# Transformer block with two gated feed-forward layers and a two-branch token mixer

A Trainium2 kernel in Tile, and a series of changes to it. Each change is traced through the code, then its result is given.

The kernel runs a feed-forward layer, a token mixer, a second feed-forward layer and a gated, normalized output on 256 rows of width 2048. In the weight matmuls each operand is split into a high and a low float32r part, and TensorE accumulates three of the four cross products in PSUM banks of 512 columns. In the feed-forward layers part of the contraction is done by a seven-product scheme: `product` fills the four banks of the next group while the current group runs its plain weight pairs. `next_weights` emits weight loads and splits a few entries ahead from the list `order`, and generators in `lanes` emit side work one step after each plain pair. Program order fixes which value each access means, and semaphores derived from those accesses order the engines and the DMAs.

## The inputs

The reference program's inputs, by name, type and shape:

~~~text
x: float32 [1, 256, 2048]
p: float32 [1, 1, 256, 256]
ffn1_norm: float32 [1, 2048]
ffn1_w_gu: float32 [1, 2048, 11264]
ffn1_w_down: float32 [1, 5632, 2048]
mix_norm: float32 [1, 2048]
w_in: float32 [1, 2048, 7184]
dn_conv: float32 [1, 4, 3072]
dn_a_log: float32 [1, 8]
dn_dt_bias: float32 [1, 8]
dn_out_norm: float32 [1, 128]
w_out: float32 [1, 2048, 2048]
ffn2_norm: float32 [1, 2048]
ffn2_w_gu: float32 [1, 2048, 11264]
ffn2_w_down: float32 [1, 5632, 2048]
ple_norm: float32 [1, 2048]
ple_w_gate: float32 [1, 2048, 2048]
ple_w_proj: float32 [1, 256, 2048]
final_norm: float32 [2048]
~~~

## The kernel

This version passes the check below. Parts that the changes do not touch are left out, as marked.

~~~python
from contextlib import ExitStack
import numpy as np
import concourse.bass as bass
import concourse.tile as tile
from concourse import mybir
from concourse._compat import with_exitstack
from concourse.masks import make_identity
F32 = mybir.dt.float32
F32R = mybir.dt.float32r
AF = mybir.ActivationFunctionType
ALU = mybir.AluOpType
AX = mybir.AxisListType
P = 128
T = 256
D = 2048
DFF = 5632
NB = 512
KD = D // P
KF = DFF // P
H = 8
LEAD = 2
PARTS = ((0, 3), (3, 7), (7, 11))
NS = 4
NS_DOWN = tuple(3 if i1 - i0 == 4 else 2 for i0, i1 in PARTS)
W_IN_ORDER = (2, 0, 4, 3, 1, 5, 8, 10, 12, 9, 11, 13, 6, 7)
NS_BEHIND = 2
PLAIN = {"1": 2, "2": 1}
EPS = 1e-6
QSCALE = P ** -0.5
@with_exitstack
def block_kernel(ctx, tc, a, out):
    nc = tc.nc
    PSUM = bass.MemoryType.PSUM
    cp = ctx.enter_context(tc.tile_pool(name="cp", bufs=1))
    wp = ctx.enter_context(tc.tile_pool(name="wp", bufs=1))
    act = ctx.enter_context(tc.tile_pool(name="act", bufs=1))
    sm = ctx.enter_context(tc.tile_pool(name="sm", bufs=1))
    ps = ctx.enter_context(tc.tile_pool(name="ps", bufs=1, space=PSUM))
    def mm_ps(name):
        return ps.tile([P, NB], F32, tag="mm", name=name, bufs=4)
    def mx_ps(name):
        return ps.tile([P, NB], F32, tag="mx", name=name, bufs=4)
    lanes = Lanes(4)
    dr = ctx.enter_context(tc.tile_pool(name="dr", bufs=1, space=bass.MemoryType.DRAM))
    def weight_pair(src, pool=wp, bufs=3, parts=1):
        raw = wp.tile([P, 2, NB], F32, tag="raw", name="raw", bufs=4)
        hi = pool.tile([P, 2, NB], F32R, tag="whi", name="whi", bufs=bufs)
        lo = pool.tile([P, 2, NB], F32R, tag="wlo", name="wlo", bufs=bufs)
        for i in range(parts):
            j = slice(2 * i // parts, 2 * (i + 1) // parts)
            nc.sync.dma_start(out=raw[:, j, :], in_=src[:, j, :])
        for i in range(parts):
            j = slice(2 * i // parts, 2 * (i + 1) // parts)
            nc.scalar.copy(hi[:, j, :], raw[:, j, :])
            nc.vector.tensor_tensor(out=lo[:, j, :], in0=raw[:, j, :], in1=hi[:, j, :], op=ALU.subtract)
        return hi, lo
    order, split, done = [], [], [0, 0]
    def next_weights():
        ahead = max(1, min(LEAD, done[1] // 2))
        while done[0] < len(order):
            kind, src = order[done[0]]
            if kind != "load" and sum(k == kind for k, _ in split) > (ahead if kind == "pair" else 1):
                break
            done[0] += 1
            if kind == "load":
                src()
            elif kind == "sum":
                split.append((kind, next(src.sums)))
            else:
                split.append((kind, weight_pair(src, parts=2 if not done[1] and not split else 1)))
        done[1] += 1
        return split.pop(0)[1]
    def accumulate(outs, xs, nk):
        for g in range(nk // 2):
            whi, wlo = next_weights()
# ... lines 76 to 84 left out
            lanes.step()
    def products(ps_t, t, xs, ws, n):
        for g, (whi, wlo) in enumerate(ws):
            for j in range(2):
                k = 2 * g + j
                xh, xl = xs(k)
                c = slice(t * P, (t + 1) * P)
                nc.tensor.matmul(ps_t, xh[:, c], whi[:, j, n], start=k == 0, stop=False)
                nc.tensor.matmul(ps_t, xh[:, c], wlo[:, j, n], start=False, stop=False)
                nc.tensor.matmul(ps_t, xl[:, c], whi[:, j, n], start=False, stop=k == 2 * len(ws) - 1)
    zero = act.tile([P, NB], F32, tag="junk", name="zero", bufs=1)
# ... lines 96 to 99 left out
    fill = sm.tile([P, 64], F32, tag="fill", name="fill")
    nc.gpsimd.memset(fill, 0.0)
    gains = cp.tile([P, 4, KD], F32, tag="gains", name="gains")
    nc.scalar.dma_start(out=gains, in_=a["gains"])
    h = act.tile([P, 2, D], F32, tag="h", name="h")
    ident = cp.tile([P, P], F32, tag="ident", name="ident")
    make_identity(nc, ident)
    mhalf = cp.tile([P, 2 * H], F32, tag="mhalf", name="mhalf")
    nc.vector.memset(mhalf, -0.5)
    warm = cp.tile([P, 16], F32, tag="warm", name="warm")
    nc.scalar.copy(warm, mhalf)
    def new_nT():
        hi = [act.tile([P, 4, T], F32R, tag="nTh", name="nTh", bufs=4) for _ in range(4)]
        lo = [act.tile([P, 4, T], F32R, tag="nTl", name="nTl", bufs=4) for _ in range(4)]
        return hi, lo
    def picker(hi, lo):
        return lambda k: (hi[k // 4][:, k % 4, :], lo[k // 4][:, k % 4, :])
    def split_scaled(hi, lo, src, gain):
        nc.scalar.activation(hi, src, AF.Copy, scale=gain)
        nc.vector.scalar_tensor_tensor(out=lo, in0=src, scalar=gain, in1=hi.bitcast(F32),
                                       op0=ALU.mult, op1=ALU.subtract)
    def transposed(src, dst=None):
        scr = dr.tile([P, 2, 4, P], F32, tag="scr", name="scr", bufs=2)
        tmp = [act.tile([P, 4, P], F32, tag="nat", name="tb", bufs=4) for _ in range(2)]
# ... lines 124 to 130 left out
        if dst is None:
            dst = [act.tile([P, 4, P], F32, tag="nat", name="tT", bufs=4) for _ in range(2)]
# ... lines 133 to 141 left out
        return dst
    def norm_block_behind(nT, which, j, tmp):
        hi, lo = nT
        yield
        tT = tmp()
        yield from transposed(lambda t: h[:, t, block(j)], tT)
        for kk in range(4):
            split_scaled(*(n[j][:, kk, :].rearrange("p (t q y) -> p (t q) y", t=2, q=4) for n in (hi, lo)),
                         tT[:, :, :, 32 * kk:32 * kk + 32].rearrange("p t q y -> p (t q) y"),
                         gains[:, which, 4 * j + kk:4 * j + kk + 1])
            if kk == 1:
                yield
    def norm_block(nT, which, j, tmp, new=mx_ps):
        if j < 3:
            lanes.add(0, norm_block_behind(nT, which, j, tmp))
# ... lines 157 to 169 left out
    def sumsq(stat, t, c, col):
        n = c.stop - c.start
        junk = act.tile([P, NB], F32, tag="junk", name="junk", bufs=1)
        nc.scalar.activation(junk[:, 0:n], h[:, t, c], AF.Square, accum_out=stat[:, t, col:col + 1])
    def block(j):
        return slice(j * NB, (j + 1) * NB)
    def new_stat():
        st = sm.tile([P, 2, 5], F32, tag="stat", name="stat", bufs=2)
        nc.vector.memset(st, 0.0)
        return st
    def rstd(stat, t=None):
        st, n = (stat, 2) if t is None else (stat[:, t:t + 1, :], 1)
        r = sm.tile([P, n], F32, tag="rstd", name="rstd", bufs=2)
        nc.vector.tensor_reduce(out=r, in_=st, axis=AX.X, op=ALU.add)
        nc.vector.tensor_scalar(out=r, in0=r, scalar1=1.0 / D, scalar2=EPS, op0=ALU.mult, op1=ALU.add)
        r2 = sm.tile([P, n], F32, tag="rstd2", name="rstd2", bufs=2)
        nc.gpsimd.tensor_tensor(out=r2, in0=r, in1=mhalf[:, 0:n], op=ALU.pow)
        return r2
    current, sides = [None], {}
    class Group:
        def __init__(self, kind, part, src, quarters, ns, bank, nb=0):
            self.kind, self.part, self.src, self.ns, self.nb, self.bank = kind, part, src, ns, nb, bank
            self.quarters, self.raw, self.first = quarters, {}, False
            self.last = part == len(PARTS) - 1
            self.banks = self.follower = None
            self.plain = [(b, g) for b in range(2) for g in range(ns, len(src[0]))]
            if kind == "dn" and nb == 0:
                self.plain.sort(key=lambda x: x[1] >= len(src[0]) - 2)
            elif kind == "behind":
                self.plain.sort(key=lambda x: x[1] // 2)
            self.sums = self.all_sums()
        def new_banks(self):
            new = mx_ps if self.bank else mm_ps
            self.banks = [new(x) for x in (("d0", "d1") * 2 if self.kind == "dn" else ("g0", "g1", "u0", "u1"))]
        def load(self, j, b):
            self.raw[j, b] = raw = current[0].tile([P, NS, NB], F32, tag=self.home[j, b], name="R")[:, 0:self.ns]
            self.queue.dma_start(out=raw, in_=self.quarters[b][j])
        def loads(self, last=None):
            free = [last.home[q] for q in ((0, 1), (1, 0), (1, 1), (0, 0))] if last else ["R0", "R1", "R2", "R3"]
            self.queue = nc.gpsimd if last else nc.sync
            use = (0, 0), (0, 1), (1, 1), (1, 0)
            self.home = dict(zip(use, free))
            return [("load", lambda q=q: self.load(*q)) for q in use]
        def all_sums(self):
            fp = current[0]
            def halved(j, b):
                w = self.raw[j, b]
                hi = fp.tile([P, NS, NB], F32R, tag="shi", name="shi", bufs=2)[:, 0:self.ns]
                lo = fp.tile([P, NS, NB], F32R, tag="slo", name="slo", bufs=2)[:, 0:self.ns]
                keep(nc.scalar.copy(hi, w))
                nc.vector.tensor_tensor(out=lo, in0=w, in1=hi, op=ALU.subtract)
                return hi, lo
            def keep(ins):
                return tc.keep_in_program_order(ins) if self.first == "2" else ins
            def add(x, y):
                keep(nc.vector.tensor_tensor(out=self.raw[x], in0=self.raw[x], in1=self.raw[y], op=ALU.add))
            def add_loaded(x, y):
                if self.first:
                    return add(x, y)
                nc.gpsimd.dma_start(out=self.raw[x], in_=self.quarters[y[1]][y[0]], accum_op=ALU.add)
            for i, q in enumerate(((0, 0), (0, 0), (0, 0), (0, 1), (1, 0), (1, 1), (0, 0))):
                ws = halved(*q)
                if i == 0:
                    add((0, 0), (0, 1))
                    add_loaded((0, 1), (1, 1))
                elif i == 1:
                    add((0, 0), (1, 1))
                elif i == 2:
                    add_loaded((0, 0), (1, 0))
                yield ws
        def product(self, i):
            if i == 0:
                self.new_banks()
            c11, c21, c12, c22 = self.banks
            out = (c11, c12, c21, c22, c11, c12, c21)[i]
            whi, wlo = next_weights()
            for g in range(self.ns):
                xh, xl = sides[self.kind](i, g)
                st, sp = i < 4 and g == 0, i < 4 and g == self.ns - 1
                nc.tensor.matmul(out, xh, whi[:, g, :], start=st, stop=False, skip_group_check=True)
                nc.tensor.matmul(out, xh, wlo[:, g, :], start=False, stop=False, skip_group_check=True)
                nc.tensor.matmul(out, xl, whi[:, g, :], start=False, stop=sp, skip_group_check=True)
            def add(out, x, op):
                part = act.tile([P, NB], F32, tag="nat", name="part", bufs=4)
                nc.scalar.copy(part, x)
                nc.vector.tensor_tensor(out=out, in0=out, in1=part, op=op)
            if i == 2:
                add(c21, c11, ALU.add)
                add(c12, c21, ALU.subtract)
            elif i == 3:
                add(c21, c22, ALU.subtract)
                add(c22, c12, ALU.add)
    def plan(n):
        def sources(name, blk):
            q, pairs = a[name + "q"][blk], a[name][blk]
            return [q[:, :, g, :].rearrange("j p n -> p j n") for g in range(q.shape[2])] + \
                [pairs[g] for g in range(pairs.shape[0])], q
        groups = []
        for p, (i0, i1) in enumerate(PARTS):
            for i in range(i0, i1):
                plain = PLAIN[n]
                if i < plain:
                    src = [([a[f"w_gu{n}0"][2 * i + b][g] for g in range(KD // 2)], None) for b in range(2)]
                else:
                    src = [sources("w_gu" + n, 2 * (i - plain) + b) for b in range(2)]
                groups.append(Group("gu", p, [x[0] for x in src], [x[1] for x in src], NS if i >= plain else 0,
                                    len(groups) % 2))
            for nb in (0, 2):
                src = [sources(f"w_down{n}{p}", nb + b) for b in range(2)]
                groups.append(Group("dn", p, [x[0] for x in src], [x[1] for x in src], NS_DOWN[p], len(groups) % 2, nb))
        if n == "2":
            src = [sources("w_behind", b) for b in range(2)]
            groups.append(Group("behind", len(PARTS), [x[0] for x in src], [x[1] for x in src], NS_BEHIND,
                                len(groups) % 2))
        if n == "1":
            groups[0].plain.sort(key=lambda x: x[1])
        made, carried = [], []
        for i, group in enumerate(groups):
            group.follower = follower = groups[i + 1] if i + 1 < len(groups) else None
            after = groups[i + 2] if i + 2 < len(groups) else None
            n_plain = len(group.plain)
            at, loads, carried = [], {0: carried}, []
            if follower is not None and follower.ns:
                first = 8 if not group.ns else 4 if follower.kind == "behind" else \
                    1 if group.kind == follower.kind else 2
                at = [min(first + j, n_plain - 1) for j in range(7)]
                if not group.ns:
                    follower.first = n
                    loads.setdefault(max(at[0] - 5, 0), []).extend(follower.loads())
                if after is not None and after.ns:
                    *three, last = after.loads(follower)
                    for x, one in zip((4, 5, 6), three):
                        loads.setdefault(at[x], []).append(one)
                    carried = [last]
            todo = []
            for j, (b, g) in enumerate(group.plain):
                todo.append(("plain", (b, g)))
                order.append(("pair", group.src[b][g]))
                if group.kind == "behind" and g == KD // 2 - 1:
                    order.append(("pair", a["w_pp"][b]))
                for x in range(7):
                    if at and at[x] == j:
                        todo.append(("seventh", x))
                        order.append(("sum", follower))
                order.extend(loads.get(j, []))
            made.append((group, todo))
        return made
    ffn_plan = {"1": plan("1")}
    order += [("pair", a["w_in"][blk][g]) for blk in W_IN_ORDER for g in range(KD // 2)]
    order += [("pair", a["w_out"][nb][g]) for nb in range(4) for g in range(KD // 2)]
    ffn_plan["2"] = plan("2")
    order += [("pair", a["w_pg"][2][g]) for g in range(KD // 2)] + [("pair", a["w_pp"][2])]
    order.append(("pair", a["w_pp"][3]))
    def halves(kind, his, los, ns, wait=0):
        for _ in range(wait):
            yield
        fp = current[0]
        sh = fp.tile([P, NS, 2, 2, P], F32R, tag="Sh", name="Sh")
        sl = fp.tile([P, NS, 2, 2, P], F32R, tag="Sl", name="Sl")
        def side(i, g):
            if i in (0, 4, 6):
                k, t = 2 * (g % 2) + (i > 0), i // 6
                c = slice(t * P, (t + 1) * P)
                return his[g // 2][:, k, c], los[g // 2][:, k, c]
            j, t = {1: (1, 1), 2: (0, 0), 3: (0, 1), 5: (1, 0)}[i]
            return sh[:, g, j, t, :], sl[:, g, j, t, :]
        sides[kind] = side
        for g0 in range(0, ns, 2):
            n = min(2, ns - g0)
            hi, lo = his[g0 // 2], los[g0 // 2]
            keep = lambda ins: ins
            if g0 and n == 1:
                keep = tc.keep_in_program_order
                yield
            if n == 2:
                x = fp.tile([P, 2 * NB], F32, tag="sil", name="S")
            else:
                x = act.tile([P, NB], F32, tag="nat", name="S", bufs=4)
            keep(nc.vector.tensor_tensor(out=x, in0=hi[:, 0:2 * n].bitcast(F32).rearrange("p k x -> p (k x)"),
                                         in1=lo[:, 0:2 * n].bitcast(F32).rearrange("p k x -> p (k x)"), op=ALU.add))
            xv = x.rearrange("p (g j t y) -> p g j t y", g=n, j=2, t=2)
            a11, a12, a21, a22 = (xv[:, :, j, t, :] for t in range(2) for j in range(2))
            for o, y, z, op in ((a22, a21, a22, ALU.subtract), (a21, a21, a11, ALU.subtract),
                                (a11, a22, a11, ALU.subtract), (a12, a11, a12, ALU.add)):
                nc.vector.tensor_tensor(out=o, in0=y, in1=z, op=op)
            sx = [y[:, g0:g0 + n].rearrange("p g j t y -> p (g j t y)") for y in (sh, sl)]
            nc.scalar.copy(sx[0], x)
            nc.vector.tensor_tensor(out=sx[1], in0=x, in1=sx[0], op=ALU.subtract)
            yield
    def ffn(n, nT, r, scale, next_norm, stat):
        xs = picker(*nT)
        late = callable(r)
        with tc.tile_pool(name="ffn", bufs=1) as fp:
            hTh, hTl = [], []
            def down_input(u, sil, th, tl, last):
                queue, keep = (nc.sync, lambda x: x) if last else (nc.scalar, tc.keep_in_program_order)
                for t in range(2):
                    nc.vector.scalar_tensor_tensor(out=sil[:, t, :], in0=u[t], scalar=r[:, t:t + 1], in1=sil[:, t, :],
                                                   op0=ALU.mult, op1=ALU.mult)
                yield
                tb = fp.tile([P, 4, 2, P], F32, tag="tT", name="tb")
                for t in range(2):
                    nc.vector.transpose(tb[:, :, t].rearrange("p c (j x) -> p c j x", j=4),
                                        sil[:, t, :].rearrange("p (j c x) -> p c j x", j=4, c=4))
                if not last:
                    yield
                scr = dr.tile([P, 4, 2, P], F32, tag="scr2", name="scr2", bufs=2)
                keep(queue.dma_start(out=scr, in_=tb))
                for _ in range(2):
                    yield
                tT = fp.tile([P, 4, 2, P], F32, tag="tT", name="tT")
                for c in range(4):
                    keep(queue.dma_start(out=tT[32 * c:32 * c + 32].rearrange("x q t i -> x q (t i)"),
                                         in_=scr[:, c].rearrange("(q x) t i -> x q (t i)", q=4)))
                for _ in range(last or 8):
                    yield
                for t in range(2):
                    hi, lo = (x[:, :, t * P:(t + 1) * P].rearrange("p j (q y) -> p q j y", q=4) for x in (th, tl))
                    tv = tT[:, :, t].rearrange("p q (j y) -> p q j y", j=4)
                    keep(nc.scalar.copy(hi, tv))
                    keep(nc.vector.tensor_tensor(out=lo, in0=tv, in1=hi, op=ALU.subtract))
            def gated(g):
                sil = fp.tile([P, 2, NB], F32, tag="sil", name="sil")
                for t in range(2):
                    nc.scalar.activation(sil[:, t, :], g[t], AF.Silu, scale=r[:, t:t + 1])
                return sil
            nxt = None
            current[0] = fp
            lanes.add(1, halves("gu", *nT, NS, 6 if late else 0))
            for group, todo in ffn_plan[n]:
                if group.kind == "behind":
                    break
                dn = group.kind == "dn"
                i0 = PARTS[group.part][0]
                if dn and group.nb and not group.last:
                    lanes.add(1, halves("gu", *nT, NS))
                elif dn and group.nb and group.follower:
                    lanes.add(1, halves("behind", *nxt, NS_BEHIND, 4))
                elif not dn and group.follower.kind == "dn":
                    lanes.add(1, halves("dn", hTh[i0:], hTl[i0:], NS_DOWN[group.part]))
                if dn and group.last and nxt is None:
                    nxt = new_nT()
                if group.banks is None:
                    group.new_banks()
                for kind, one in todo:
                    if kind == "seventh":
                        group.follower.product(one)
                        continue
                    b, g = one
                    whi, wlo = next_weights()
                    for j in range(2):
                        k = 2 * g + j
                        xh, xl = picker(hTh, hTl)(2 * PARTS[group.part][0] * 2 + k) if dn else xs(k)
                        st, sp = not group.ns and k == 0, k == 2 * len(group.src[b]) - 1
                        for t in range(2):
                            c = slice(t * P, (t + 1) * P)
                            out = group.banks[2 * b + t]
                            nc.tensor.matmul(out, xh[:, c], whi[:, j, :], start=st, stop=False, skip_group_check=True)
                            nc.tensor.matmul(out, xh[:, c], wlo[:, j, :], start=False, stop=False, skip_group_check=True)
                            nc.tensor.matmul(out, xl[:, c], whi[:, j, :], start=False, stop=sp, skip_group_check=True)
                    lanes.step()
                    if g < len(group.src[b]) - 1:
                        continue
                    outs = group.banks[2 * b:2 * b + 2]
                    if dn:
                        nb = group.nb + b
                        for t in range(2):
                            hb = h[:, t, block(nb)]
                            nc.vector.scalar_tensor_tensor(out=hb, in0=outs[t], scalar=scale, in1=hb,
                                                           op0=ALU.mult, op1=ALU.add)
                            if group.last:
                                sumsq(stat, t, block(nb), nb)
                        if group.last:
                            norm_block(nxt, next_norm, nb, lambda: fp.tile([P, 2, 4, P], F32, tag="tT", name="tT"),
                                       mm_ps if group.follower or n == "2" else mx_ps)
                            lanes.advance(0)
                    elif b == 0:
                        if not late:
                            sil = gated(outs)
                    else:
                        if late:
                            r = r()
                            sil = gated(group.banks[0:2])
                            late = False
                        th = fp.tile([P, 4, T], F32R, tag="hTh", name="hTh", bufs=max(i1 - i0 for i0, i1 in PARTS))
                        tl = fp.tile([P, 4, T], F32R, tag="hTl", name="hTl", bufs=max(i1 - i0 for i0, i1 in PARTS))
                        hTh.append(th)
                        hTl.append(tl)
                        i0, i1 = PARTS[group.part]
                        last = (3 if i1 - i0 == 4 else 2) if len(hTh) == i1 else 0
                        gen = down_input(outs, sil, th, tl, last)
                        next(gen)
                        lanes.finish(0)
                        lanes.add(0, gen)
                        if last:
                            lanes.advance(0)
        return nxt
    nT = new_nT()
    def load_x(k0):
        xp = act.tile([P, 2, T], F32, tag="nat", name="xT", bufs=4)
        if k0 == 0:
            nc.sync.dma_start(out=xp[:, 0, :], in_=a["xT"][:, 0, :])
            nc.scalar.dma_start(out=xp[:, 1, :], in_=a["xT"][:, 1, :])
        else:
            nc.sync.dma_start(out=xp, in_=a["xT"][:, k0:k0 + 2, :])
        for k in (k0, k0 + 1):
            split_scaled(nT[0][k // 4][:, k % 4, :], nT[1][k // 4][:, k % 4, :], xp[:, k - k0, :],
                         gains[:, 0, k:k + 1])
    stat = new_stat()
    r_first = []
    def first_loads():
        todo = [(t, j) for t in range(2) for j in range(4)]
        xs_at = {2 * k - 1 if k < 4 else k + 3: 2 * k for k in range(1, KD // 2)}
        for i in range(1, 16):
            if i in xs_at:
                load_x(xs_at[i])
            if 5 <= i < 13:
                t, j = todo[i - 5]
                nc.sync.dma_start(out=h[:, t, block(j)], in_=a["x"][t * P:(t + 1) * P, block(j)])
            if 7 <= i < 15:
                t, j = todo[i - 7]
                sumsq(stat, t, block(j), j)
            yield
        r_first.append(rstd(stat))
    load_x(0)
    lanes.add(0, first_loads())
    def r1():
        lanes.drain()
        return r_first[0]
    stat2 = new_stat()
    nT = ffn("1", nT, r1, 0.5, 1, stat2)
    stat = stat2
    r = rstd(stat)
# ... lines 503 to 509 left out
    with tc.tile_pool(name="fin", bufs=1) as fp:
        fg = fp.tile([P, D], F32, tag="fg", name="fg")
        nc.scalar.dma_start(out=fg, in_=a["final_norm"].broadcast_to([P, D]))
        ph = fp.tile([P, 2, T], F32R, tag="ph", name="ph")
        pl = fp.tile([P, 2, T], F32R, tag="pl", name="pl")
        def split_p():
            pT = act.tile([P, 2, T], F32, tag="nat", name="pT", bufs=4)
            nc.sync.dma_start(out=pT, in_=a["pT"])
            for _ in range(3):
                yield
            nc.scalar.copy(ph, pT)
            nc.vector.tensor_tensor(out=pl, in0=pT, in1=ph, op=ALU.subtract)
        lanes.add(2, split_p())
        stat = new_stat()
        hf = fp.tile([P, 2, D], F32, tag="hf", name="hf")
        xs = picker(*nT)
        def gated(e, gt, c, t, col):
            n = c.stop - c.start
            s = act.tile([P, NB], F32, tag="nat", name="sg", bufs=4)[:, 0:n]
            nc.scalar.activation(s, gt, AF.Sigmoid, scale=r[:, t:t + 1])
            nc.vector.tensor_tensor(out=s, in0=e, in1=s, op=ALU.mult)
            nc.vector.tensor_tensor(out=h[:, t, c], in0=h[:, t, c], in1=s, op=ALU.add)
            sumsq(stat, t, c, col)
            nc.vector.tensor_tensor(out=hf[:, t, c], in0=h[:, t, c], in1=fg[:, c], op=ALU.mult)
        def embed(new):
            e = [new("e") for _ in range(2)]
            accumulate(e, lambda k: (ph[:, k, :], pl[:, k, :]), 2)
            return e
# ... lines 538 to 577 left out
    def __init__(self, n):
        self.q = [[] for _ in range(n)]
    def add(self, lane, gen):
        self.q[lane].append(gen)
    def advance(self, lane):
        if self.q[lane]:
            try:
                next(self.q[lane][0])
            except StopIteration:
                self.q[lane].pop(0)
    def step(self):
        for lane in range(len(self.q)):
            self.advance(lane)
    def finish(self, lane):
        while self.q[lane]:
            self.advance(lane)
    def drain(self):
        while any(self.q):
            self.step()
def mixer(tc, nc, a, act, mm_ps, mx_ps, accumulate, picker, new_nT, norm_block, sumsq, block, lanes, transposed,
# ... lines 598 to 600 left out
    CONV, CHAIN, STICK, SYSTEM = 0, 1, 2, 3
    blocks = list(W_IN_ORDER)
    with tc.tile_pool(name="mix", bufs=1) as mp, \
            tc.tile_pool(name="dram", bufs=1, space=bass.MemoryType.DRAM) as dp:
        one = mp.tile([P, 1], F32, tag="one", name="one")
        nc.gpsimd.memset(one, 1.0)
        tri = mp.tile([P, P], F32, tag="tri", name="tri")
# ... lines 608 to 611 left out
        conv = mp.tile([P, 3 * H, 4], F32, tag="conv", name="conv")
        nc.scalar.dma_start(out=conv, in_=a["conv"])
        onorm = mp.tile([P, P], F32, tag="onorm", name="onorm")
        nc.scalar.dma_start(out=onorm, in_=a["dn_out_norm"].broadcast_to([P, P]))
        alog = mp.tile([P, H], F32, tag="alog", name="alog")
        nc.scalar.dma_start(out=alog, in_=a["a_log"].broadcast_to([P, H]))
        dtb = mp.tile([P, H], F32, tag="dtb", name="dtb")
        nc.scalar.dma_start(out=dtb, in_=a["dt_bias"].broadcast_to([P, H]))
        Z = mp.tile([P, H, P], F32, tag="Z", name="Z")
        nc.gpsimd.memset(Z, 0.0)
        X = mp.tile([P, H, C64], F32, tag="X", name="X")
        nc.gpsimd.memset(X, 0.0)
        def natural(blk):
            assert blk == blocks.pop(0)
            o = [mm_ps("pj") for _ in range(2)]
            accumulate(o, xs, KD)
            return o
        def to_sbuf(o, dst=None):
            res = []
            for t in range(2):
                s = dst[t] if dst else act.tile([P, NB], F32, tag="nat", name="nat", bufs=4)
                nc.scalar.activation(s, o[t], AF.Copy, scale=r[:, t:t + 1])
                res.append(s)
            return res
        def transpose_pair(nat, pr):
            tr = mx_ps("tr_p")
            for q in range(2):
                for t in range(2):
                    nc.tensor.transpose(tr[:, q * T + t * P:q * T + (t + 1) * P],
                                        nat[t][:, (2 * pr + q) * P:(2 * pr + q + 1) * P], ident)
            return tr
        def transpose4(name, src):
            tr = mx_ps(name)
            for c in range(4):
                nc.tensor.transpose(tr[:, c * P:(c + 1) * P], src(c), ident)
            return tr
        def bc(x):
            return x.rearrange("p (c o) -> p c o", o=1).broadcast_to([P, 4, P])
        def v3(x):
            return x.rearrange("p (c e) -> p c e", c=4)
        def s2(name):
            return mp.tile([P, NB], F32, tag="s2", name=name, bufs=4)
        def w4(name, dt=F32):
            return mp.tile([P, 4 * T], dt, tag="w4", name=name, bufs=6)
        def small(name):
            return mp.tile([P, 2, H], F32, tag=name, name=name)
        xa, beta, nbeta, g, tmp = small("xa"), small("beta"), small("nbeta"), small("g"), small("tmp")
        sB, eG, eT = small("sB"), small("eG"), small("eT")
        cs = mp.tile([P, 3, 2, H], F32, tag="cs", name="cs")
        gc, g1, g2 = cs[:, 0], cs[:, 1], cs[:, 2]
        decayed = []
        def decay_and_beta():
            wab = mp.tile([P, KD, 16], F32, tag="sol", name="wabr")
# ... lines 665 to 667 left out
            wpads = [mp.tile([P, 4, P], F32R, tag="s2", name="wpad", bufs=4) for _ in range(2)]
# ... lines 669 to 691 left out
            ab = mp.tile([P, 2, 16], F32, tag="ab", name="ab")
# ... lines 693 to 702 left out
            ea = mp.tile([P, H], F32, tag="ea", name="ea")
# ... lines 704 to 729 left out
        fill = mp.tile([P, 88], F32, tag="fill", name="fill")
        nc.gpsimd.memset(fill, 0.0)
        knq = [[mp.tile([P, 4, 2, P], F32, tag="kq", name="knq", bufs=4) for _ in range(2)] for _ in range(2)]
        kdec = [mp.tile([P, NB], F32, tag="kd", name="kdec", bufs=2) for _ in range(2)]
        vn_ = [w4("v").rearrange("p (t x) -> p t x", t=2) for _ in range(2)]
        rq = [mp.tile([P, 8], F32, tag="rq", name="rq", bufs=2) for _ in range(2)]
        ready = [0, 0]
        def rnorm(tr, ss, t):
            for c in range(4):
                junk = act.tile([P, NB], F32, tag="junk", name="junk", bufs=1)
                nc.scalar.activation(junk[:, 0:P], tr[:, c * P:(c + 1) * P], AF.Square,
                                     accum_out=ss[:, t * 4 + c:t * 4 + c + 1])
        def inv_sqrt(ss, dst):
            nc.vector.tensor_scalar(out=dst, in0=ss, scalar1=EPS, scalar2=None, op0=ALU.add)
            nc.gpsimd.tensor_tensor(out=dst, in0=dst, in1=mhalf[:, 0:8], op=ALU.pow)
        def conv_silu(nat, part, hg):
            y = mp.tile([P, 4 * T + P], F32, tag="cT", name="cT", bufs=4)[:, 0:4 * T]
# ... lines 747 to 773 left out
            else:
                ss = mp.tile([P, 8], F32, tag="ss", name="ss", bufs=2)
# ... lines 776 to 795 left out
        def dn_block(part, hg):
            nat = to_sbuf(natural(2 * part + hg))
            lanes.add(CONV, conv_silu(nat, part, hg))
        o_nat = [mp.tile([P, 2, NB], F32, tag="onat", name="onat", bufs=2) for _ in range(2)]
        systems, solved, chain_done = {}, [False, False], [False, False]
        def system(hg):
# ... lines 802 to 819 left out
            AT = w4("AT").rearrange("p (t c i) -> p t c i", t=2, c=4)
# ... lines 821 to 834 left out
            N = dec.rearrange("p t c i -> p (t c) i")
            sc = dp.tile([H, 4, 32, 32], F32, tag="sc", name="sc", bufs=2)
# ... lines 837 to 841 left out
            L = mp.tile([P, 4 * T], F32, tag="lt", name="L")
            nc.sync.dma_start(out=L, in_=sc.rearrange("x b j i -> (x b) (j i)")
                              .rearrange("q (o n) -> q o n", o=1).broadcast_to([32, 4, 1024]))
            sol = mp.tile([P, 8, 32], F32, tag="sol", name="sol")
# ... lines 846 to 849 left out
        def chain(hg):
# ... lines 851 to 857 left out
            for i in range(1, 32):
                pm = mp.tile([P, 8, 32], F32, tag="pm", name="pm")
# ... lines 860 to 864 left out
            sc2 = dp.tile([H, 4, 32, 32], F32, tag="sc2", name="sc2", bufs=2)
# ... lines 866 to 906 left out
            def each(pst, lhs, rhs):
                for c in range(4):
                    cc = slice(c * P, (c + 1) * P)
                    nc.tensor.matmul(pst[:, cc], lhs(c), rhs[:, cc], start=True, stop=True)
# ... lines 911 to 917 left out
            S = s2("S")
# ... lines 919 to 925 left out
            R = s2("R")
# ... lines 927 to 940 left out
            coef = mp.tile([P, 8], F32, tag="coef", name="coef", bufs=2)
# ... lines 942 to 960 left out
        def sb_transposed(nat, dst, part, hg):
            if part == 0:
                parts = yield from transposed(lambda t: nat[t])
                qv = dst.rearrange("p (c t q y) -> p t q c y", c=4, t=2, q=4)
                for t in range(2):
                    nc.scalar.copy(qv[:, t], parts[t].rearrange("p q (c y) -> p q c y", c=4))
            else:
                yield from transposed(lambda t: nat[t], dst.rearrange("p (t q x) -> p t q x", t=2, q=4))
            sb_ready[hg] += 1
        def sb_block(part, hg):
            full = mp.tile([P, 4 * T], F32, tag="sb", name="sb", bufs=6)
            o = natural(8 + 2 * part + hg)
            (sq, sk, sv)[part].append(full)
            if part < 2:
                lanes.add(CONV, sb_transposed(to_sbuf(o), full, part, hg))
            else:
                to_sbuf(o, [full[:, t * NB:(t + 1) * NB] for t in range(2)])
                sb_ready[hg] += 1
        sbT = ([], [])
        def stick_a(hd):
# ... lines 981 to 986 left out
            st = mp.tile([P, 3, P + T], F32, tag="cT", name="st", bufs=4)
# ... lines 988 to 1000 left out
            return st
        def stick_b(st):
            at = mx_ps("at")
            for b in range(3):
                nc.tensor.transpose(at[:, b * P:(b + 1) * P], st[:, 0, b * P:(b + 1) * P], ident)
            nc.scalar.copy(st[:, 1], at[:, 0:P + T])
        def stick_c(hd, st):
            hg, c = hd // 4, hd % 4
            aT = st[:, 1]
            o = mx_ps("so")
            nc.tensor.matmul(o[:, 0:T], sv[hg][:, c * P:(c + 1) * P], aT[:, 0:T], start=True, stop=False)
            nc.tensor.matmul(o[:, P:T], sv[hg][:, NB + c * P:NB + (c + 1) * P], aT[:, T:T + P], start=False, stop=True)
            hi, lo = sbT[0][hg][:, c, :], sbT[1][hg][:, c, :]
            nc.scalar.copy(hi, o[:, 0:T])
            nc.vector.tensor_tensor(out=lo, in0=o[:, 0:T], in1=hi, op=ALU.subtract)
        def stick():
            while not chain_done[0] or 1 not in systems:
                yield
            for part in range(2):
                sbT[part].append(mp.tile([P, 4, T], F32R, tag="kq", name="sbT", bufs=4))
# ... lines 1021 to 1034 left out
        def gate(y, hg):
# ... lines 1036 to 1039 left out
            yT = mp.tile([P, 4 * T + P], F32, tag="cT", name="yT", bufs=4)[:, 0:4 * T] \
                .rearrange("p (t q x) -> p t q x", t=2, q=4)
            yield from transposed(lambda t: y[t], yT)
            if hg == 0:
                th, tl = (mp.tile([P, 4 * T], F32R, tag="sb", name="dnT", bufs=6)
                          .rearrange("p (c x) -> p c x", c=4) for _ in range(2))
            else:
                th, tl = (mp.tile([P, 4, T], F32R, tag="kq", name="dnT", bufs=4) for _ in range(2))
# ... lines 1048 to 1064 left out
        for hg in range(2):
            zp = natural(6 + hg)
            y = [act.tile([P, NB], F32, tag="nat", name="zg", bufs=4) for _ in range(2)]
# ... lines 1068 to 1071 left out
        def pick(k):
            oT, hg = ((dnT, 0), (sbT, 0), (sbT, 1), (dnT, 1))[k // 4]
            while len(oT[0]) <= hg or oT is sbT and lanes.q[STICK]:
                lanes.step()
            return oT[0][hg][:, k % 4, :], oT[1][hg][:, k % 4, :]
        for nb in range(4):
# ... lines 1078 to 1083 left out
            norm_block(nxt, 2, nb, lambda: mp.tile([P, 4 * T + P], F32, tag="cT", name="tT", bufs=4)[:, 0:4 * T]
                       .rearrange("p (t q x) -> p t q x", t=2, q=4))
    return nxt
def _blocks(w, cols=NB):
    k, n = w.shape
    return np.ascontiguousarray(w.reshape(k // 256, 2, P, n // cols, cols).transpose(3, 0, 2, 1, 4))
def _parted(m, name, b, ns):
    m[name + "q"] = np.ascontiguousarray(b[:, :ns].transpose(0, 3, 2, 1, 4))
    m[name] = np.ascontiguousarray(b[:, ns:])
def _layout(i):
# ... lines 1094 to 1100 left out
    for n in "12":
        b = _blocks(f[f"ffn{n}_w_gu"][0])
        nb = DFF // NB
        b = np.stack([b[:nb], b[nb:]], axis=1).reshape(b.shape)
        m[f"w_gu{n}0"] = np.ascontiguousarray(b[:2 * PLAIN[n]])
        _parted(m, f"w_gu{n}", b[2 * PLAIN[n]:], NS)
        b = _blocks(f[f"ffn{n}_w_down"][0])
        for p, (i0, i1) in enumerate(PARTS):
            _parted(m, f"w_down{n}{p}", b[:, 2 * i0:2 * i1], NS_DOWN[p])
    _parted(m, "w_behind", _blocks(f["ple_w_gate"][0])[0:2], NS_BEHIND)
    w = f["w_in"][0]
# ... lines 1112 to 1125 left out
def kernel(**inputs):
    import concourse.bacc as _bacc
    from concourse.bass_utils import run_bass_kernel_spmd as _run
    nc = _bacc.Bacc("TRN2", target_bir_lowering=False, num_devices=1, dynamic_dma_scratch_size=4096)
    arrays, aps = {}, {}
    for name, v in _layout(inputs).items():
        arrays[f"in_{name}"] = v
        aps[name] = nc.dram_tensor(f"in_{name}", v.shape, mybir.dt.from_np(v.dtype), kind="ExternalInput").ap()
    out = nc.dram_tensor("out_dram", (T, D), F32, kind="ExternalOutput").ap()
    with tile.TileContext(nc) as tc:
        block_kernel(tc, aps, out)
    r = _run(nc, [arrays], core_ids=[0])
    return r.results[0]["out_dram"].reshape(1, T, D)
~~~

## The check

Each version is built for the chip and then run in the instruction-level simulator with its race detector on. The run must end, and the outputs must be finite and agree with the reference within bounds. A version can fail by a data race (a PSUM bank conflict among them), a semaphore race, a deadlock, NaN or inf, wrong values, a read of memory that it has not written, or a refusal by the build. The simulator fills memory that was never written with NaN and refuses most reads of bytes that still belong to an earlier tile. Tile gives a tile its slot at its first write; tiles of one tag take their slots in the order in which the code first writes them, while other ready work may be reordered; a deadlock over slots is found when the kernel is built.

## Change 1, to the kernel above

~~~diff
--- before.py
+++ after.py
@@ -21,7 +21,7 @@
 LEAD = 2
 PARTS = ((0, 3), (3, 7), (7, 11))
 NS = 4
-NS_DOWN = tuple(3 if i1 - i0 == 4 else 2 for i0, i1 in PARTS)
+NS_DOWN = (2, 4, 3)
 W_IN_ORDER = (2, 0, 4, 3, 1, 5, 8, 10, 12, 9, 11, 13, 6, 7)
 NS_BEHIND = 2
 PLAIN = {"1": 2, "2": 1}
@@ -276,7 +276,8 @@
                                     len(groups) % 2))
             for nb in (0, 2):
                 src = [sources(f"w_down{n}{p}", nb + b) for b in range(2)]
-                groups.append(Group("dn", p, [x[0] for x in src], [x[1] for x in src], NS_DOWN[p], len(groups) % 2, nb))
+                groups.append(Group("dn", p, [x[0] for x in src], [x[1] for x in src], NS_DOWN[p],
+                                    len(groups) % 2, nb))
         if n == "2":
             src = [sources("w_behind", b) for b in range(2)]
             groups.append(Group("behind", len(PARTS), [x[0] for x in src], [x[1] for x in src], NS_BEHIND,
@@ -320,20 +321,28 @@
     ffn_plan["2"] = plan("2")
     order += [("pair", a["w_pg"][2][g]) for g in range(KD // 2)] + [("pair", a["w_pp"][2])]
     order.append(("pair", a["w_pp"][3]))
-    def halves(kind, his, los, ns, wait=0):
-        for _ in range(wait):
-            yield
-        fp = current[0]
-        sh = fp.tile([P, NS, 2, 2, P], F32R, tag="Sh", name="Sh")
-        sl = fp.tile([P, NS, 2, 2, P], F32R, tag="Sl", name="Sl")
+    def new_sides(kind, his, los):
+        sh, sl = [current[0].tile([P, 4, NS, P], F32R, tag=x, name=x) for x in ("Sh", "Sl")]
         def side(i, g):
             if i in (0, 4, 6):
                 k, t = 2 * (g % 2) + (i > 0), i // 6
                 c = slice(t * P, (t + 1) * P)
                 return his[g // 2][:, k, c], los[g // 2][:, k, c]
-            j, t = {1: (1, 1), 2: (0, 0), 3: (0, 1), 5: (1, 0)}[i]
-            return sh[:, g, j, t, :], sl[:, g, j, t, :]
+            jt = {1: 3, 2: 0, 3: 1, 5: 2}[i]
+            return sh[:, jt, g, :], sl[:, jt, g, :]
         sides[kind] = side
+        return sh, sl
+    def kept_sides(his, los, copy):
+        yield
+        both = new_sides("gu", his, los)
+        for jt in (3, 0, 1, 2):
+            for i in range(2):
+                nc.sync.dma_start(out=both[i][:, jt].bitcast(F32), in_=copy[:, i, jt])
+    def halves(kind, his, los, ns, wait=0, copy=None):
+        for _ in range(wait):
+            yield
+        fp = current[0]
+        both = new_sides(kind, his, los)
         for g0 in range(0, ns, 2):
             n = min(2, ns - g0)
             hi, lo = his[g0 // 2], los[g0 // 2]
@@ -352,10 +361,16 @@
             for o, y, z, op in ((a22, a21, a22, ALU.subtract), (a21, a21, a11, ALU.subtract),
                                 (a11, a22, a11, ALU.subtract), (a12, a11, a12, ALU.add)):
                 nc.vector.tensor_tensor(out=o, in0=y, in1=z, op=op)
-            sx = [y[:, g0:g0 + n].rearrange("p g j t y -> p (g j t y)") for y in (sh, sl)]
-            nc.scalar.copy(sx[0], x)
-            nc.vector.tensor_tensor(out=sx[1], in0=x, in1=sx[0], op=ALU.subtract)
-            yield
+            xs = x.rearrange("p (g c y) -> p c g y", g=n, c=4)
+            sx = [y[:, :, g0:g0 + n, :] for y in both]
+            nc.scalar.copy(sx[0], xs)
+            nc.vector.tensor_tensor(out=sx[1], in0=xs, in1=sx[0], op=ALU.subtract)
+            yield
+        if copy is not None:
+            for _ in range(4):
+                yield
+            for i in range(2):
+                nc.sync.dma_start(out=copy[:, i], in_=both[i].bitcast(F32))
     def ffn(n, nT, r, scale, next_norm, stat):
         xs = picker(*nT)
         late = callable(r)
@@ -395,14 +410,15 @@
                 return sil
             nxt = None
             current[0] = fp
-            lanes.add(1, halves("gu", *nT, NS, 6 if late else 0))
+            copy = dr.tile([P, 2, 4, NS, P], F32, tag="sides", name="sides", bufs=2)
+            lanes.add(1, halves("gu", *nT, NS, 6 if late else 0, copy))
             for group, todo in ffn_plan[n]:
                 if group.kind == "behind":
                     break
                 dn = group.kind == "dn"
                 i0 = PARTS[group.part][0]
                 if dn and group.nb and not group.last:
-                    lanes.add(1, halves("gu", *nT, NS))
+                    lanes.add(1, kept_sides(*nT, copy))
                 elif dn and group.nb and group.follower:
                     lanes.add(1, halves("behind", *nxt, NS_BEHIND, 4))
                 elif not dn and group.follower.kind == "dn":
~~~

The change sets `NS_DOWN` to (2, 4, 3), reorders the `Sh` and `Sl` layout, and saves the first "gu" sides in a DRAM tile that `kept_sides` reloads for later parts. Two things are to be checked: whether the last `down_input` of each part writes `th` and `tl` before a plain pair reads them, and whether `kept_sides` restores from `copy` what `side` expects before `product` reads it.

Part 1 holds blocks 3 to 6, so its `dn` groups have 8 weight pairs, and with `NS_DOWN` of 4 the plain ones are g = 4 to 7. For `nb` 0 the sort on `x[1] >= len(src[0]) - 2` gives (0,4), (0,5), (1,4), (1,5), (0,6), so the fifth pair reads `hTh[6]`. That block's `down_input` has `last` 3. `lanes.advance(0)` brings it to the first of two yields; the steps after pairs 1 to 4 take the second yield and three of `range(last or 8)`; the step after pair 5 emits `nc.scalar.copy(hi, tv)`.

`lanes.step()` stands behind the matmuls, so pair 5 reads `hTh[6]` before its first write. Of four `hTh` slots, blocks 3 to 5 hold three and the fourth last belonged to part 0. The read meets that older tile's bytes; a chip would multiply stale values.

`copy` is stored and reloaded under the same `jt` and g indices, within the first group and by the second step of a `dn` group. Product 1, after pair 4, finds its sides: this place holds.

Verdict: it reads memory that it has not written, or goes out of bounds.

Result: the version read memory that it had not written, or went out of bounds.

~~~text
RuntimeError: Attempt to read data for sbuf tensor hTh_3011 (id: 535) accessed memory that's potentially conflicting with
  - hTh_1241 (line 470, id: 233)
~~~

## Change 2, to the kernel above

~~~diff
--- before.py
+++ after.py
@@ -249,16 +249,13 @@
                 nc.tensor.matmul(out, xh, whi[:, g, :], start=st, stop=False, skip_group_check=True)
                 nc.tensor.matmul(out, xh, wlo[:, g, :], start=False, stop=False, skip_group_check=True)
                 nc.tensor.matmul(out, xl, whi[:, g, :], start=False, stop=sp, skip_group_check=True)
-            def add(out, x, op):
+            if i < 2:
+                nc.scalar.copy((c11, c22)[i], out)
+            elif i < 4:
                 part = act.tile([P, NB], F32, tag="nat", name="part", bufs=4)
-                nc.scalar.copy(part, x)
-                nc.vector.tensor_tensor(out=out, in0=out, in1=part, op=op)
-            if i == 2:
-                add(c21, c11, ALU.add)
-                add(c12, c21, ALU.subtract)
-            elif i == 3:
-                add(c21, c22, ALU.subtract)
-                add(c22, c12, ALU.add)
+                nc.scalar.copy(part, c21)
+                x = (c12, c22)[i - 2]
+                nc.vector.tensor_tensor(out=x, in0=x, in1=part, op=ALU.subtract)
     def plan(n):
         def sources(name, blk):
             q, pairs = a[name + "q"][blk], a[name][blk]
@@ -349,7 +346,7 @@
                                          in1=lo[:, 0:2 * n].bitcast(F32).rearrange("p k x -> p (k x)"), op=ALU.add))
             xv = x.rearrange("p (g j t y) -> p g j t y", g=n, j=2, t=2)
             a11, a12, a21, a22 = (xv[:, :, j, t, :] for t in range(2) for j in range(2))
-            for o, y, z, op in ((a22, a21, a22, ALU.subtract), (a21, a21, a11, ALU.subtract),
+            for o, y, z, op in ((a22, a21, a22, ALU.subtract), (a21, a11, a21, ALU.subtract),
                                 (a11, a22, a11, ALU.subtract), (a12, a11, a12, ALU.add)):
                 nc.vector.tensor_tensor(out=o, in0=y, in1=z, op=op)
             sx = [y[:, g0:g0 + n].rearrange("p g j t y -> p (g j t y)") for y in (sh, sl)]
@@ -374,14 +371,14 @@
                 if not last:
                     yield
                 scr = dr.tile([P, 4, 2, P], F32, tag="scr2", name="scr2", bufs=2)
-                keep(queue.dma_start(out=scr, in_=tb))
-                for _ in range(2):
+                for q in range(4):
+                    keep(queue.dma_start(out=scr[:, q].rearrange("(c x) t i -> x c (t i)", c=4),
+                                         in_=tb[32 * q:32 * q + 32].rearrange("x c t i -> x c (t i)")))
+                for _ in range(2 if last else 4):
                     yield
                 tT = fp.tile([P, 4, 2, P], F32, tag="tT", name="tT")
-                for c in range(4):
-                    keep(queue.dma_start(out=tT[32 * c:32 * c + 32].rearrange("x q t i -> x q (t i)"),
-                                         in_=scr[:, c].rearrange("(q x) t i -> x q (t i)", q=4)))
-                for _ in range(last or 8):
+                keep(nc.sync.dma_start(out=tT, in_=scr))
+                for _ in range(last or 6):
                     yield
                 for t in range(2):
                     hi, lo = (x[:, :, t * P:(t + 1) * P].rearrange("p j (q y) -> p q j y", q=4) for x in (th, tl))
~~~

The change replaces the bank additions in `product` with copies and subtractions, reverses the `a21` subtraction in `halves`, and moves the reordering of `scr` from its read to its write. Two things are to be checked: whether `c11`, `c12`, `c21` and `c22` each hold their intended sums after the seven products, and whether `tT` receives the same elements as before through `scr`.

Call the products P0 to P6. `out` is still `(c11, c12, c21, c22, c11, c12, c21)[i]`, and `st` is still true at g = 0 for i < 4. Product 0 fills `c11`, which is copied onto itself; P4 joins it, and that bank is right. Product 1 fills `c12` and is copied to `c22`. Product 2 starts `c21` afresh, so `c21` holds P2 alone and `c12` becomes P1 - P2. Product 3 goes to `c22` with a start flag and overwrites the copied P1; the subtraction leaves P3 - P2.

With `a21` now A11 - A21, the scheme needs P1 - P0 - P2 + P5 in `c12`, P0 + P2 + P3 + P6 in `c21` and P1 - P0 - P2 - P3 in `c22`. `c12` lacks -P0, `c21` lacks P0 + P3, and `c22` has P3 with the wrong sign and neither P1 nor P0.

For `scr`, row 32c + x, column q now receives `tb` row 32q + x, column c, and `tT` copies it straight. The old read made the same exchange, so `tT` is unchanged. Three of four banks carry wrong sums into the output.

Verdict: it gives wrong values.

Result: the version gave wrong values.

~~~text
output 0 (1, 256, 2048): relative error 1.239e+00 (under 2e-2 is asked for); farthest at (0, 178, 734): -69.98343658447266 for 80.31978607177734
~~~

## Change 3, to the kernel above

~~~diff
--- before.py
+++ after.py
@@ -241,11 +241,15 @@
             if i == 0:
                 self.new_banks()
             c11, c21, c12, c22 = self.banks
-            out = (c11, c12, c21, c22, c11, c12, c21)[i]
+            out = (c21, c12, c21, c21, c11, c12, c21)[i]
             whi, wlo = next_weights()
+            if i == 0 and self.first == "2":
+                for x in (c11, c22):
+                    nc.tensor.matmul(x, sides[self.kind](0, 0)[0], whi[:, 0, :], start=True, stop=True,
+                                     skip_group_check=True)
             for g in range(self.ns):
                 xh, xl = sides[self.kind](i, g)
-                st, sp = i < 4 and g == 0, i < 4 and g == self.ns - 1
+                st, sp = i < 2 and g == 0, i < 4 and g == self.ns - 1
                 nc.tensor.matmul(out, xh, whi[:, g, :], start=st, stop=False, skip_group_check=True)
                 nc.tensor.matmul(out, xh, wlo[:, g, :], start=False, stop=False, skip_group_check=True)
                 nc.tensor.matmul(out, xl, whi[:, g, :], start=False, stop=sp, skip_group_check=True)
~~~

The change sends products 0, 2 and 3 to `c21`, limits start flags to the first two products, and adds a starting matmul on `c11` and `c22` where `first` is "2". Two things are to be checked: whether `c11` and `c22` hold the terms that the `add` calls read from them, and whether the written-bits of all four banks suit each later matmul without a start flag.

In plan "1" groups 0 and 1 have `ns` 0, and group 2 is the first with `ns` 4; `follower.first = n` gives it "1". Its banks come from `mm_ps`, whose four slots group 0's banks held. During group 1, product 0 writes `c21`, product 1 writes `c12`, and product 2 adds to `c21`. Then `add(c21, c11, ALU.add)` runs `nc.scalar.copy(part, x)` on `c11`. The starting matmuls need `self.first == "2"`, and the first write to `c11` is product 4, emitted later. The copy reads bytes still owned by a bank of group 0, and the simulator refuses it. A chip would take in stale sums; `c22` is in the same state at product 3.

In plan "1" the start flags of `product` fall only on `c21` and `c12`. By the Trainium skill's page "PSUM — Partial Sum Buffer", a matmul without one adds where the bit is set, and group 0's full-width matmuls left it set, so product 4 would add P4 to stale data. In the group whose `first` is "2", `c11` would hold one partial product instead of P0. That fault of value comes later than the refused read.

Verdict: it reads memory that it has not written, or goes out of bounds.

Result: the version read memory that it had not written, or went out of bounds.

~~~text
RuntimeError: Attempt to read data for psum tensor g0_722 (id: 10) accessed memory that's potentially conflicting with
  - u1_124 (line 40, id: 5)
~~~

## Change 4, to the kernel above

~~~diff
--- before.py
+++ after.py
@@ -241,24 +241,25 @@
             if i == 0:
                 self.new_banks()
             c11, c21, c12, c22 = self.banks
-            out = (c11, c12, c21, c22, c11, c12, c21)[i]
+            out = (c21, c12, c21, c21, c11, c12, c21)[i]
             whi, wlo = next_weights()
+            if i == 0 and self.first == "2":
+                for x in (c11, c22):
+                    nc.tensor.matmul(x, sides[self.kind](0, 0)[0], whi[:, 0, :], start=True, stop=True,
+                                     skip_group_check=True)
             for g in range(self.ns):
                 xh, xl = sides[self.kind](i, g)
-                st, sp = i < 4 and g == 0, i < 4 and g == self.ns - 1
+                st, sp = i < 2 and g == 0, i < 4 and g == self.ns - 1
                 nc.tensor.matmul(out, xh, whi[:, g, :], start=st, stop=False, skip_group_check=True)
                 nc.tensor.matmul(out, xh, wlo[:, g, :], start=False, stop=False, skip_group_check=True)
                 nc.tensor.matmul(out, xl, whi[:, g, :], start=False, stop=sp, skip_group_check=True)
-            def add(out, x, op):
+            if i < 2:
+                nc.scalar.copy((c11, c22)[i], out)
+            elif i < 4:
                 part = act.tile([P, NB], F32, tag="nat", name="part", bufs=4)
-                nc.scalar.copy(part, x)
-                nc.vector.tensor_tensor(out=out, in0=out, in1=part, op=op)
-            if i == 2:
-                add(c21, c11, ALU.add)
-                add(c12, c21, ALU.subtract)
-            elif i == 3:
-                add(c21, c22, ALU.subtract)
-                add(c22, c12, ALU.add)
+                nc.scalar.copy(part, c21)
+                x = (c12, c22)[i - 2]
+                nc.vector.tensor_tensor(out=x, in0=x, in1=part, op=ALU.subtract)
     def plan(n):
         def sources(name, blk):
             q, pairs = a[name + "q"][blk], a[name][blk]
@@ -374,14 +375,14 @@
                 if not last:
                     yield
                 scr = dr.tile([P, 4, 2, P], F32, tag="scr2", name="scr2", bufs=2)
-                keep(queue.dma_start(out=scr, in_=tb))
-                for _ in range(2):
+                for q in range(4):
+                    keep(queue.dma_start(out=scr[:, q].rearrange("(c x) t i -> x c (t i)", c=4),
+                                         in_=tb[32 * q:32 * q + 32].rearrange("x c t i -> x c (t i)")))
+                for _ in range(2 if last else 4):
                     yield
                 tT = fp.tile([P, 4, 2, P], F32, tag="tT", name="tT")
-                for c in range(4):
-                    keep(queue.dma_start(out=tT[32 * c:32 * c + 32].rearrange("x q t i -> x q (t i)"),
-                                         in_=scr[:, c].rearrange("(q x) t i -> x q (t i)", q=4)))
-                for _ in range(last or 8):
+                keep(nc.sync.dma_start(out=tT, in_=scr))
+                for _ in range(last or 6):
                     yield
                 for t in range(2):
                     hi, lo = (x[:, :, t * P:(t + 1) * P].rearrange("p j (q y) -> p q j y", q=4) for x in (th, tl))
~~~

The change accumulates products 0, 2 and 3 in `c21`, forms the other banks by copies and subtractions, adds starting matmuls where `first` is "2", and reorders `scr` on its write. Two things are to be checked: whether product 3 enters `c21` and `c22` with the sign that `a21` in `halves` gives it, and whether the written-bits of `c11` and `c22` are set when matmuls accumulate onto copied values.

Call the products P0 to P6, with A and B the activation and weight quarters. `c21` takes P0, which is copied to `c11`; `c12` takes P1, copied to `c22`. Product 2 makes `c21` P0 + P2, and `c12` becomes P1 - P0 - P2, as it should. Product 3 reads side (0, 1), which `halves` still forms as `(a21, a21, a11, ALU.subtract)`, so P3 = (A21 - A11)(B12 + B22). It is added to `c21`, and `c22` becomes P1 - P0 - P2 - P3.

The result A21·B11 + A22·B21 needs P0 + P2 - P3 + P6, and A21·B12 + A22·B22 needs P1 - P0 - P2 + P3. `c21` is therefore too large by 2·P3 and `c22` too small by 2·P3, in every group with `ns` above 0.

ScalarE copies leave the written-bits alone, as the Trainium skill's page "PSUM — Partial Sum Buffer" states. Full-width matmuls of an earlier group set them in `c11` and `c22`, and where `first` is "2" the starting matmuls cover all 512 columns. Accumulation works, but half of each such group's rows get wrong values.

Verdict: it gives wrong values.

Result: the version gave wrong values.

~~~text
output 0 (1, 256, 2048): relative error 9.923e-01 (under 2e-2 is asked for); farthest at (0, 149, 313): 72.83540344238281 for -75.37322235107422
~~~

## Change 5, to the kernel above

~~~diff
--- before.py
+++ after.py
@@ -21,7 +21,7 @@
 LEAD = 2
 PARTS = ((0, 3), (3, 7), (7, 11))
 NS = 4
-NS_DOWN = tuple(3 if i1 - i0 == 4 else 2 for i0, i1 in PARTS)
+NS_DOWN = (2, 4, 3)
 W_IN_ORDER = (2, 0, 4, 3, 1, 5, 8, 10, 12, 9, 11, 13, 6, 7)
 NS_BEHIND = 2
 PLAIN = {"1": 2, "2": 1}
@@ -276,7 +276,8 @@
                                     len(groups) % 2))
             for nb in (0, 2):
                 src = [sources(f"w_down{n}{p}", nb + b) for b in range(2)]
-                groups.append(Group("dn", p, [x[0] for x in src], [x[1] for x in src], NS_DOWN[p], len(groups) % 2, nb))
+                groups.append(Group("dn", p, [x[0] for x in src], [x[1] for x in src], NS_DOWN[p],
+                                    len(groups) % 2, nb))
         if n == "2":
             src = [sources("w_behind", b) for b in range(2)]
             groups.append(Group("behind", len(PARTS), [x[0] for x in src], [x[1] for x in src], NS_BEHIND,
@@ -320,20 +321,28 @@
     ffn_plan["2"] = plan("2")
     order += [("pair", a["w_pg"][2][g]) for g in range(KD // 2)] + [("pair", a["w_pp"][2])]
     order.append(("pair", a["w_pp"][3]))
-    def halves(kind, his, los, ns, wait=0):
-        for _ in range(wait):
-            yield
-        fp = current[0]
-        sh = fp.tile([P, NS, 2, 2, P], F32R, tag="Sh", name="Sh")
-        sl = fp.tile([P, NS, 2, 2, P], F32R, tag="Sl", name="Sl")
+    def new_sides(kind, his, los):
+        sh, sl = [current[0].tile([P, 4, NS, P], F32R, tag=x, name=x) for x in ("Sh", "Sl")]
         def side(i, g):
             if i in (0, 4, 6):
                 k, t = 2 * (g % 2) + (i > 0), i // 6
                 c = slice(t * P, (t + 1) * P)
                 return his[g // 2][:, k, c], los[g // 2][:, k, c]
-            j, t = {1: (1, 1), 2: (0, 0), 3: (0, 1), 5: (1, 0)}[i]
-            return sh[:, g, j, t, :], sl[:, g, j, t, :]
+            jt = {1: 3, 2: 0, 3: 1, 5: 2}[i]
+            return sh[:, jt, g, :], sl[:, jt, g, :]
         sides[kind] = side
+        return sh, sl
+    def kept_sides(his, los, copy):
+        yield
+        both = new_sides("gu", his, los)
+        for jt in (3, 0, 1, 2):
+            for i in range(2):
+                nc.sync.dma_start(out=both[i][:, jt].bitcast(F32), in_=copy[:, i, jt])
+    def halves(kind, his, los, ns, wait=0, copy=None):
+        for _ in range(wait):
+            yield
+        fp = current[0]
+        both = new_sides(kind, his, los)
         for g0 in range(0, ns, 2):
             n = min(2, ns - g0)
             hi, lo = his[g0 // 2], los[g0 // 2]
@@ -352,10 +361,16 @@
             for o, y, z, op in ((a22, a21, a22, ALU.subtract), (a21, a21, a11, ALU.subtract),
                                 (a11, a22, a11, ALU.subtract), (a12, a11, a12, ALU.add)):
                 nc.vector.tensor_tensor(out=o, in0=y, in1=z, op=op)
-            sx = [y[:, g0:g0 + n].rearrange("p g j t y -> p (g j t y)") for y in (sh, sl)]
-            nc.scalar.copy(sx[0], x)
-            nc.vector.tensor_tensor(out=sx[1], in0=x, in1=sx[0], op=ALU.subtract)
-            yield
+            xs = x.rearrange("p (g c y) -> p c g y", g=n, c=4)
+            sx = [y[:, :, g0:g0 + n, :] for y in both]
+            nc.scalar.copy(sx[0], xs)
+            nc.vector.tensor_tensor(out=sx[1], in0=xs, in1=sx[0], op=ALU.subtract)
+            yield
+        if copy is not None:
+            for _ in range(4):
+                yield
+            for i in range(2):
+                nc.sync.dma_start(out=copy[:, i], in_=both[i].bitcast(F32))
     def ffn(n, nT, r, scale, next_norm, stat):
         xs = picker(*nT)
         late = callable(r)
@@ -395,14 +410,15 @@
                 return sil
             nxt = None
             current[0] = fp
-            lanes.add(1, halves("gu", *nT, NS, 6 if late else 0))
+            copy = dr.tile([P, 2, 4, NS, P], F32, tag="sides", name="sides", bufs=2)
+            lanes.add(1, halves("gu", *nT, NS, 6 if late else 0, copy))
             for group, todo in ffn_plan[n]:
                 if group.kind == "behind":
                     break
                 dn = group.kind == "dn"
                 i0 = PARTS[group.part][0]
                 if dn and group.nb and not group.last:
-                    lanes.add(1, halves("gu", *nT, NS))
+                    lanes.add(1, kept_sides(*nT, copy))
                 elif dn and group.nb and group.follower:
                     lanes.add(1, halves("behind", *nxt, NS_BEHIND, 4))
                 elif not dn and group.follower.kind == "dn":
@@ -456,7 +472,7 @@
                         hTh.append(th)
                         hTl.append(tl)
                         i0, i1 = PARTS[group.part]
-                        last = (3 if i1 - i0 == 4 else 2) if len(hTh) == i1 else 0
+                        last = (4 - NS_DOWN[group.part] + 2 if i1 - i0 == 4 else 2) if len(hTh) == i1 else 0
                         gen = down_input(outs, sil, th, tl, last)
                         next(gen)
                         lanes.finish(0)
~~~

The change sets `NS_DOWN` to (2, 4, 3), saves the "gu" sides in DRAM for `kept_sides` to reload in a new layout, and derives `last` from `NS_DOWN` for four-block parts. Two things are to be checked: whether the last `down_input` of each part writes `th` and `tl` before a plain pair reads them, and whether `kept_sides` restores what `side` expects before `product` reads it.

A part's last `down_input` reaches the first of two yields in `lanes.advance(0)`, uses the second after pair 1, issues the `tT` loads after pair 2, and writes `th` and `tl` after pair 2 + `last`. Parts 0 and 1 have `last` 2 (for part 1, 4 - 4 + 2), so the write follows pair 4. Part 0 has plain g = 2 to 5 and part 1 g = 4 to 7; sorted, four pairs precede the first that reads the last block. Part 2 has `last` 3 and g = 3 to 7: the write follows pair 5, the read is in pair 7. Each write comes first.

The sides (j, t) now sit at `jt` = 2j + t, and `{1: 3, 2: 0, 3: 1, 5: 2}` names the same four as before. `halves` fills all four g in two rounds and stores `copy` at step 13 of the first group, or step 7 in the second layer; that group has 16 steps. `kept_sides` reloads index for index at step 2 of the second `dn` group. Product 1, the first to read `Sh`, follows pair 4 there. Both places hold.

Verdict: it passes the check.

Result: the version passed the check.
